# A change to a kernel

A Trainium2 kernel in Tile. Each change is traced through the code before it is run; then its result is given, and at the end why.

## The inputs

From the reference program:

~~~python
D_MODEL = 1024
BATCH = 1
SEQ = 2048
DEPTH = 1
DEC_BATCH = 8
DEC_SEQ = 8
PAST_LEN = 16384
PAGE_SIZE = 128
H_A = 8
DK_A = 128
DV_A = 128
QK_A = H_A * DK_A
D_A = H_A * DV_A
CHUNK = 64
D_B = 1024
CONV_W = 31
PLE_DIM = 256
EPS = 1e-6
SPLIT_SIZES = (QK_A, QK_A, D_A, D_A, D_B, D_B, D_B, D_MODEL, D_MODEL)
N_IN = sum(SPLIT_SIZES)
SPLIT_POINTS = tuple(int(v) for v in np.cumsum(SPLIT_SIZES)[:-1])
kernel_name = "hybrid_hgrn2_conformer_step"
_first_inputs = setup_inputs
_narrow_inputs = setup_inputs
~~~

The reference program's inputs, by name, type and shape:

~~~text
x_prompt: float32 [1, 2048, 1024]
x_sample: float32 [8, 8, 1024]
state_hgrn: float32 [1, 8, 8, 128, 128]
state_conv: float32 [1, 8, 30, 1024]
p_prompt: float32 [1, 1, 2048, 256]
p_sample: float32 [1, 8, 8, 256]
lb_param: float32 [1, 1024]
norm_mix: float32 [1, 1024]
w_in: float32 [1, 1024, 9216]
b_in: float32 [1, 9216]
gnorm_a: float32 [1, 1024]
w_br_a: float32 [1, 1024, 1024]
conv_w: float32 [1, 31, 1024]
conv_b: float32 [1, 1024]
ln_g: float32 [1, 1024]
ln_b: float32 [1, 1024]
w_br_b: float32 [1, 1024, 1024]
w_o: float32 [1, 1024, 1024]
w_ple: float32 [1, 256, 1024]
w_ple_gate: float32 [1, 1024, 1024]
norm_ple: float32 [1, 1024]
norm_final: float32 [1024]
~~~

## The kernel

This version passes the check below. Parts that the changes do not touch are left out, as marked.

~~~python
import bisect
from contextlib import ExitStack
import concourse.bass as bass
import concourse.tile as tile
from concourse import mybir
from concourse._compat import with_exitstack
from concourse.masks import make_identity
F32 = mybir.dt.float32
F32R = mybir.dt.float32r
I32 = mybir.dt.int32
AF = mybir.ActivationFunctionType
ALU = mybir.AluOpType
PSUM = bass.MemoryType.PSUM
DRAM = bass.MemoryType.DRAM
P = 128
KB = 8
D = 1024
NH = 8
SEQ = 2048
NS = 64
T = SEQ + NS
HALF = 1024
# ... lines 23 to 28 stand in the diff
def f32(ap):
    return ap.bitcast(F32)
@with_exitstack
def tile_hybrid_step(
    ctx: ExitStack,
    tc: tile.TileContext,
    x_prompt, x_sample, state_hgrn, state_conv, p_prompt, p_sample, lb_param, norm_mix,
    w_in, b_in, gnorm_a, w_br_a, conv_w, conv_b, ln_g, ln_b, w_br_b, w_o, w_ple,
    w_ple_gate, norm_ple, norm_final,
    y_p, y_s, nh_p, nc_p, nh_s, nc_s,
):
# ... lines 40 to 43 left out
    y_s2 = y_s.rearrange("b t d -> (b t) d")
    dram = ctx.enter_context(tc.tile_pool(name="dram", bufs=1, space=DRAM))
    g_dr = dram.tile([D, T], F32, name="g_dr")
    cv_dr = dram.tile([D, T], F32, name="cv_dr")
    zb_dr = dram.tile([D, T], F32, name="zb_dr")
    ma_dr = dram.tile([D, T], F32, name="ma_dr")
    mb_dr = dram.tile([D, T], F32, name="mb_dr")
    am_dr = dram.tile([D, T], F32, name="am_dr")
    mgh_dr = dram.tile([D, T], F32, name="mgh_dr")
    mgl_dr = dram.tile([D, T], F32, name="mgl_dr")
    const = ctx.enter_context(tc.tile_pool(name="const", bufs=1))
    xres = ctx.enter_context(tc.tile_pool(name="xres", bufs=1))
    st12 = ExitStack()
    wp = st12.enter_context(tc.tile_pool(name="wp", bufs=3, side="right"))
    stg = st12.enter_context(tc.tile_pool(name="stg", bufs=5, side="right"))
    ps_mm = st12.enter_context(tc.tile_pool(name="ps_mm", bufs=3, space=PSUM))
    st1 = ExitStack()
    c1 = st1.enter_context(tc.tile_pool(name="c1", bufs=1))
    h2 = st1.enter_context(tc.tile_pool(name="h2", bufs=2))
    h1 = st1.enter_context(tc.tile_pool(name="h1", bufs=1))
    xp = st1.enter_context(tc.tile_pool(name="xp", bufs=3))
    sm = st1.enter_context(tc.tile_pool(name="sm", bufs=4))
    ps_1 = st1.enter_context(tc.tile_pool(name="ps_1", bufs=1, space=PSUM))
    ident = const.tile([P, P], F32, name="ident")
    make_identity(nc, ident)
# ... lines 69 to 73 left out
    tr = ps_1.tile([P, G], F32, tag="tr", name="tr")
    nc.tensor.transpose(tr[:, 0:P], vrow, ident)
# ... lines 76 to 89 left out
    lbv = c1.tile([P, NH], F32, name="lbv")
    oml = c1.tile([P, NH], F32, name="oml")
    lbt = vcol[:, 72 + 8 * LBP:80 + 8 * LBP]
    lmx = c1.tile([P, NH], F32, name="lmx")
# ... lines 94 to 97 left out
    nc.vector.tensor_tensor(out=oml, in0=oml, in1=lbv, op=ALU.mult)
    nc.vector.tensor_copy(lmx, oml)
    nc.vector.tensor_tensor(out=lbv, in0=oml, in1=lmx, op=ALU.subtract)
    nc.vector.tensor_scalar(out=oml, in0=lbv, scalar1=-1.0, scalar2=1.0, op0=ALU.mult, op1=ALU.add)
    cw_r = xp.tile([CW, D], F32, tag="xt", name="cw_r", bufs=4)
    nc.sync.dma_start(out=cw_r, in_=conv_w[0])
    cw = c1.tile([P, KB, 32], F32, name="cw")
    tr = ps_1.tile([P, G], F32, tag="tr", name="tr")
    for j in range(KB):
        nc.tensor.transpose(tr[:, 32 * j:32 * j + CW], cw_r[:, P * j:P * (j + 1)], ident[0:CW, 0:CW])
    nc.vector.tensor_copy(cw[:, :, 0:CW], tr[:, 0:256].rearrange("p (j i) -> p j i", i=32)[:, :, 0:CW])
    dmask = c1.tile([P, 32], F32, name="dmask")
    nc.vector.tensor_reduce(
        out=dmask, in_=ident.rearrange("p (a t) -> p t a", t=32), axis=mybir.AxisListType.X, op=ALU.add)
    lmask = {}
    for h in (1, 2, 4, 8, 16):
        nb = 16 // h
        red = c1.tile([P, 16], F32, name="red", tag="red", bufs=2)
        nc.vector.tensor_reduce(
            out=red[:, 0:nb], in_=dmask.rearrange("p (b e i) -> p b e i", e=2, i=h)[:, :, 0, :],
            axis=mybir.AxisListType.X, op=ALU.add)
        m = c1.tile([P, 16], I32, name=f"lmask{h}")
        nc.vector.tensor_copy(
            m.rearrange("p (b i) -> p b i", i=h), red[:, 0:nb].unsqueeze(2).broadcast_to([P, nb, h]))
        lmask[h] = m
    smask = c1.tile([NS, 8], F32, name="smask")
    nc.vector.tensor_reduce(
        out=smask, in_=ident[0:NS, 0:NS].rearrange("p (b i) -> p b i", i=8), axis=mybir.AxisListType.X, op=ALU.add)
# ... lines 126 to 128 left out
    at = c1.tile([P, 4, P], F32, name="at")
    at_s = c1.tile([NS, NS], F32, name="at_s")
    qm = c1.tile([P, 8, NS], F32, name="qm")
    for t in (at, at_s, qm):
        nc.gpsimd.memset(t, 0.0)
    s_all = c1.tile([P, NH, P], F32, name="s_all")
    tails = c1.tile([P, NH, 30], F32, name="tails")
    nc.gpsimd.memset(tails, 0.0)
    d32p = ps_1.tile([P, 5, 96], F32, name="d32p")
    nc.vector.memset(d32p, 0.0)
    units = []
    clock = [0.0]
    class Unit:
        def __init__(self, n, block, xs, c0, evac, extra=0.0):
            self.n, self.block, self.xs, self.c0, self.evac = n, block, xs, c0, evac
            self.pre, self.post = [], []
            self.i = len(units)
            units.append(self)
            clock.append(clock[-1] + n / 512.0 + extra)
    blocks = []
    class Block:
        def __init__(self, src):
            self.src = src
            self.i = len(blocks)
            self.raw = self.hi = self.lo = None
            blocks.append(self)
    def load_raw(b):
        b.raw = wp.tile([P, KB, P], F32, tag="raw", name="raw", bufs=2)
        nc.sync.dma_start(out=b.raw, in_=b.src.rearrange("(k p) c -> p k c", p=P))
    def split_w(b):
        b.hi = wp.tile([P, KB, P], F32R, tag="whi", name="whi")
        b.lo = wp.tile([P, KB, P], F32R, tag="wlo", name="wlo")
        nc.scalar.activation(out=b.hi, in_=b.raw, func=AF.Copy)
        nc.vector.tensor_tensor(out=b.lo, in0=b.raw, in1=f32(b.hi), op=ALU.subtract)
        b.raw = None
    X = {}
    def x_alloc(slot, cap=None):
        cap = cap or (512, 576)[slot]
        X[slot] = (xres.tile([P, KB, cap], F32R, tag=f"x{slot}h", name=f"x{slot}h"),
                   xres.tile([P, KB, cap], F32R, tag=f"x{slot}l", name=f"x{slot}l"))
    xt = {}
    def x_load(b):
        n = P if b < 16 else NS
# ... lines 172 to 175 left out
    def x_norm(b):
        n = P if b < 16 else NS
# ... lines 178 to 183 left out
        nc.gpsimd.tensor_tensor(out=rs[0:n], in0=ss[0:n, 0:1], in1=ss[0:n, 1:2], op=ALU.add)
        nc.gpsimd.tensor_scalar(out=rs[0:n], in0=rs[0:n], scalar1=1.0 / D, scalar2=EPS, op0=ALU.mult, op1=ALU.add)
        nc.gpsimd.tensor_tensor(out=rs[0:n], in0=rs[0:n], in1=mhalf[0:n], op=ALU.pow)
        nc.vector.tensor_scalar(out=t[0:n], in0=t[0:n], scalar1=rs[0:n], scalar2=None, op0=ALU.mult)
    def x_transpose(slot, bs, pool_tags):
        xh, xl = X[slot]
        bs4 = [b for b in bs if b < 16]
        for k in range(KB):
# ... lines 192 to 194 left out
            for i, b in enumerate(bs4):
                nc.tensor.transpose(pt[:, P * i:P * (i + 1)], xt[b][:, P * k:P * (k + 1)], ident)
            nc.scalar.activation(out=xh[:, k, 0:n], in_=pt[:, 0:n], func=AF.Copy, scale=vc(NMIX, k))
            nc.vector.scalar_tensor_tensor(
                out=xl[:, k, 0:n], in0=pt[:, 0:n], scalar=vc(NMIX, k), in1=f32(xh[:, k, 0:n]),
                op0=ALU.mult, op1=ALU.subtract)
    def x_transpose_sample(slot, pool_tags):
        xh, xl = X[slot]
        pool, tag = pool_tags[0]
        pt = pool.tile([P, G], F32, tag=tag, name="xtr")
        for k in range(KB):
            nc.tensor.transpose(pt[:, NS * k:NS * (k + 1)], xt[16][0:NS, P * k:P * (k + 1)], ident[0:NS, 0:NS])
        for k in range(KB):
            nc.scalar.activation(out=xh[:, k, 512:576], in_=pt[:, NS * k:NS * (k + 1)], func=AF.Copy, scale=vc(NMIX, k))
            nc.vector.scalar_tensor_tensor(
# ... lines 210 to 215 stand in the diff
    class Hgrn:
        def __init__(self, j, tok0, smp):
            self.j, self.tok0, self.smp = j, tok0, smp
            self.n = 576 if smp else 512
            self.m = 5 if smp else 4
            self.kq = self.rp = self.v = self.za = None
        def alloc_kq(self):
# ... lines 223 to 239 left out
        def v_turn(self):
            self.v = h2.tile([P, 4, P], F32, tag="v", name="v")
            pt = ps_1.tile([P, G], F32, tag="tr", name="vtr")
            for c in range(4):
                nc.tensor.transpose(pt[:, P * c:P * (c + 1)], self.vt[:, P * c:P * (c + 1)], ident)
            nc.scalar.activation(out=self.v, in_=pt.rearrange("p (c d) -> p c d", c=4), func=AF.Copy)
        def v_turn_sample(self):
            self.vs = h1.tile([NS, P], F32, tag="vs", name="vs")
            pt = ps_1.tile([P, G], F32, tag="tr", name="vtr")
            nc.tensor.transpose(pt[0:NS, 0:P], self.vt[:, 512:576], ident)
            nc.scalar.activation(out=self.vs, in_=pt[0:NS, 0:P], func=AF.Copy)
            self.s0 = xp.tile([P, 8, P], F32, tag="xt", name="s0", bufs=4)
            nc.sync.dma_start(out=self.s0, in_=state_hgrn[0, :, self.j].rearrange("b k v -> k b v"))
            self.vm = xp.tile([NS, 8, P], F32, tag="xt", name="vm", bufs=4)
            nc.gpsimd.tensor_tensor(
                out=self.vm, in0=self.vs.unsqueeze(1).broadcast_to([NS, 8, P]),
                in1=smask.unsqueeze(2).broadcast_to([NS, 8, P]), op=ALU.mult)
        def prep(self):
            n, j = self.n, self.j
            f = self.rp[:, 1, 0:n]
            nc.vector.tensor_scalar(
                out=f, in0=f, scalar1=oml[:, j:j + 1], scalar2=lbv[:, j:j + 1], op0=ALU.mult, op1=ALU.add)
            nc.scalar.activation(out=self.kq[:, 0, 0:n], in_=f, func=AF.Identity, scale=-1.0, bias=1.0)
            nc.vector.tensor_scalar(out=f, in0=f, scalar1=1e-30, scalar2=None, op0=ALU.max)
        def grow(self, h):
# ... lines 265 to 268 left out
            nc.vector.tensor_tensor(out=io, in0=io, in1=tt, op=ALU.mult)
        def decay(self, h):
# ... lines 271 to 277 left out
            nc.vector.tensor_tensor(out=o, in0=a, in1=b, op=ALU.mult)
        def chunks(self, h):
            for c in range(4):
                yield c, 4
            if self.smp and h <= 4:
# ... lines 283 to 290 left out
        def mm_level(self, h):
            lv = lvl[h.bit_length() % 3]
            kk = self.kq if h == 1 else lv
            if h == 16:
                self.ab = ps_1.tile([P, 4, P], F32, tag="ab", name="ab")
# ... lines 296 to 311 left out
        def evac_diag(self):
            m = self.m
            self.d32 = h1.tile([P, 5, 32], F32, tag="d32", name="d32")
            nc.vector.tensor_tensor(
                out=self.d32[:, 0:m], in0=d32p[:, 0:m, 0:32], in1=dmask.unsqueeze(1).broadcast_to([P, m, 32]),
                op=ALU.mult)
# ... lines 318 to 326 left out
        def gather(self):
# ... lines 328 to 335 left out
            if self.smp:
# ... lines 337 to 339 left out
        def final(self):
            n = self.n
            nc.vector.tensor_tensor(
                out=self.kq[:, :, 0:n], in0=self.kq[:, :, 0:n], in1=self.rp[:, :, 0:n], op=ALU.mult)
            if self.smp:
                nc.vector.tensor_copy(
                    view(qm, 0, [[72, 8], [1, 8]]), self.kq[:, 1, 512:576].rearrange("p (b i) -> p b i", i=8))
        def k_turn(self):
            self.kt = h1.tile([P, 4, P], F32, tag="kt", name="kt")
            pt = ps_1.tile([P, G], F32, tag="tr", name="ktr")
            for c in range(4):
                nc.tensor.transpose(pt[:, P * c:P * (c + 1)], self.kq[:, 0, P * c:P * (c + 1)], ident)
            nc.scalar.activation(out=self.kt, in_=pt.rearrange("p (c d) -> p c d", c=4), func=AF.Copy)
        def k_turn_sample(self):
            self.kts = h1.tile([NS, P], F32, tag="kts", name="kts")
            pt = ps_1.tile([P, G], F32, tag="tr", name="ktr")
            nc.tensor.transpose(pt[0:NS, 0:P], self.kq[:, 0, 512:576], ident)
            nc.scalar.activation(out=self.kts, in_=pt[0:NS, 0:P], func=AF.Copy)
        def mm_kv(self):
            self.kv = ps_1.tile([P, 4, P], F32, tag="kv", name="kv")
            for c in range(4):
                nc.tensor.matmul(self.kv[:, c, :], lhsT=self.kt[:, c, :], rhs=self.v[:, c, :], start=True, stop=True)
        def chain(self):
            j = self.j
            prev = s_state.get(j)
            st = h2.tile([P, 4, P], F32, tag="st", name="st")
            self.s = [prev]
            for c in range(4):
                out = st[:, c, :]
                if c == 3 and self.tok0 == HALF - G:
                    out = s_all[:, j, :]
                if prev is None:
                    nc.vector.tensor_copy(out, self.kv[:, c, :])
                else:
                    nc.vector.scalar_tensor_tensor(
                        out=out, in0=prev, scalar=self.rp[:, 1, P * c + P - 1:P * c + P], in1=self.kv[:, c, :],
                        op0=ALU.mult, op1=ALU.add)
                prev = out
# ... lines 378 to 384 stand in the diff
                last = self.s[c] is None
                nc.tensor.matmul(self.o[:, c, :], lhsT=at[:, c, :], rhs=self.v[:, c, :], start=True, stop=last)
                if not last:
                    nc.tensor.matmul(
                        self.o[:, c, :], lhsT=self.kq[:, 1, P * c:P * (c + 1)], rhs=self.s[c], start=False, stop=True)
        def norm(self, o, n, m):
            ss = sm.tile([P, 4], F32, tag="oss", name="oss")
            on = h1.tile([P, 4, P], F32, tag="on", name="on")
# ... lines 393 to 395 left out
            nc.gpsimd.tensor_scalar(
                out=rs[0:n, 0:m], in0=ss[0:n, 0:m], scalar1=1.0 / P, scalar2=EPS, op0=ALU.mult, op1=ALU.add)
# ... lines 398 to 402 left out
        def norm_o(self):
            self.on = self.norm(self.o, P, 4)
        def turn_o(self):
            j, t0 = self.j, self.tok0
            pt = ps_1.tile([P, G], F32, tag="tr", name="otr")
            for c in range(4):
                nc.tensor.transpose(pt[:, P * c:P * (c + 1)], self.on[:, c, :], ident)
# ... lines 410 to 435 stand in the diff
            j = self.j
            pt = ps_1.tile([P, G], F32, tag="tr", name="otr")
            nc.tensor.transpose(pt[:, 0:NS], self.ons[0:NS, 0, :], ident[0:NS, 0:NS])
# ... lines 439 to 445 stand in the diff
            def put(t, *fns):
                for fn in fns:
                    at_time(t0 + t, fn, 0)
            put(0.0, self.prep)
            put(1.0, self.mm_diag)
            for i, h in enumerate((1, 2, 4, 8, 16, 32, 64)):
                put(0.75 * i, lambda h=h: self.decay(h), lambda h=h: self.grow(h))
                put(0.75 * i + 1.0, lambda h=h: self.mm_level(h))
            put(3.2, self.evac_diag, lambda: self.evac_level(1), lambda: self.evac_level(2))
            put(4.5, lambda: self.evac_level(4), lambda: self.evac_level(8))
            put(5.25, self.final)
            put(5.4, lambda: self.evac_level(16))
            put(6.25, self.k_turn)
            put(6.6, self.gather)
            put(7.25, self.mm_kv)
            put(8.2, self.chain)
            put(9.0, self.mm_o)
            put(9.9, self.norm_o)
# ... lines 464 to 473 stand in the diff
    u_prev = {}
    class Conv:
        def __init__(self, j, tok0, smp):
            self.j, self.tok0, self.smp = j, tok0, smp
            self.u = None
        def evac_gb(self, ps, n):
            self.sg = h1.tile([P, G], F32, tag="sg", name="sg")
            nc.scalar.activation(out=self.sg[:, 0:n], in_=ps[:, 0:n], func=AF.Sigmoid, bias=bias("gb", self.j))
        def evac_ga(self, ps, o, n):
            j = self.j
            if self.u is None:
                self.u = h2.tile([P, 30 + G], F32, tag="u", name="u")
                prev = u_prev.get(j)
                prev = tails[:, j, :] if prev is None else prev
                nc.scalar.activation(out=self.u[:, 0:30], in_=prev, func=AF.Copy)
                if self.smp:
                    self.us = h1.tile([P, 8, 38], F32, tag="us", name="us")
            a = min(n, G - o)
            nc.vector.scalar_tensor_tensor(
                out=self.u[:, 30 + o:30 + o + a], in0=ps[:, 0:a], scalar=bias("ga", j), in1=self.sg[:, 0:a],
                op0=ALU.add, op1=ALU.mult)
            if o + n >= G:
                u_prev[j] = self.u[:, G:G + 30]
                if self.tok0 + G == HALF:
                    nc.vector.tensor_copy(tails[:, j, :], self.u[:, G:G + 30])
                    u_prev[j] = None
            if n > a:
                nc.vector.scalar_tensor_tensor(
                    out=self.us[:, :, 30:38], in0=ps[:, a:n].rearrange("p (b i) -> p b i", i=8), scalar=bias("ga", j),
                    in1=self.sg[:, a:n].rearrange("p (b i) -> p b i", i=8), op0=ALU.add, op1=ALU.mult)
        def taps(self, i0, i1):
            j = self.j
            if i0 == 0:
                self.acc = h2.tile([P, G], F32, tag="acc", name="acc")
            for i in range(i0, i1):
                w = cw[:, j, i:i + 1]
                if i == 0:
                    nc.vector.tensor_scalar(
                        out=self.acc, in0=self.u[:, 0:G], scalar1=w, scalar2=vc(CB, j), op0=ALU.mult, op1=ALU.add)
                else:
# ... lines 514 to 520 stand in the diff
            for e in range(2):
                r = sm.tile([120, P], F32, tag="scr", name="scr", bufs=2)
                nc.sync.dma_start(
                    out=r, in_=state_conv[0, 4 * e:4 * e + 4, :, P * j:P * (j + 1)].rearrange("b r c -> (b r) c"))
                self.sc.append(r)
        def state_in(self):
            j = self.j
            for e in range(2):
                r = self.sc[e]
                pt = ps_1.tile([P, G], F32, tag="tr", name="sctr")
# ... lines 531 to 553 stand in the diff
                self.accs = h1.tile([P, 8, 8], F32, tag="accs", name="accs")
            for i in range(i0, i1):
                w = cw[:, j, i:i + 1]
                if i == 0:
                    nc.vector.tensor_scalar(
                        out=self.accs, in0=self.us[:, :, 0:8], scalar1=w, scalar2=vc(CB, j), op0=ALU.mult, op1=ALU.add)
                else:
# ... lines 561 to 587 stand in the diff
            c0 = UNIT_OF[kind] * D + P * j
            bl[kind] = Block(w_in[0][:, c0:c0 + P])
        hg = [Hgrn(j, hf * HALF + G * s, hf == 1 and s == 1) for s in range(2)]
        cv = [Conv(j, hf * HALF + G * s, hf == 1 and s == 1) for s in range(2)]
        def add(kind, part):
            s, t0, c0, n = part
            evac = {
# ... lines 595 to 598 left out
                "zb": lambda ps: spill(zb_dr, j, AF.Silu, "zb", ps, t0, n),
                "ma": lambda ps: spill(ma_dr, j, AF.Sigmoid, "ma", ps, t0, n),
                "mb": lambda ps: spill(mb_dr, j, AF.Sigmoid, "mb", ps, t0, n),
                "gb": lambda ps: cv[s].evac_gb(ps, n),
                "ga": lambda ps: cv[s].evac_ga(ps, c0, n),
# ... lines 604 to 610 left out
        t_q, t_v, t_u = {}, {}, {}
        for kind, part in seq:
            add(kind, part)
            {"q": t_q, "v": t_v, "f": {}}[kind][part[0]] = clock[-1]
        for kind in ("za", "zb"):
            for part in parts:
                add(kind, part)
        for part in parts:
            add("gb", part)
            add("ga", part)
            t_u[part[0]] = clock[-1]
        for kind in ("ma", "mb"):
            for part in parts:
# ... lines 624 to 632 stand in the diff
    class GLoad:
        def __init__(self, slot, t0, n):
            self.slot, self.t0, self.n = slot, t0, n
            self.parts = []
        def load(self, pool, tag, shape, bufs, k0, k1, o, n):
            t = pool.tile(shape, F32, tag=tag, name="gl", bufs=bufs)
            v = view(t, 0, [[shape[-1] if len(shape) == 3 else n, k1 - k0], [1, n]])
            t0 = self.t0 + o
            nc.sync.dma_start(out=v, in_=g_dr[P * k0:P * k1, t0:t0 + n].rearrange("(k p) t -> p k t", p=P))
            self.parts.append((v, k0, k1, o, n))
# ... lines 643 to 649 left out
                        out=xl[:, k, o:o + n], in0=v[:, k - k0, :], in1=f32(xh[:, k, o:o + n]), op=ALU.subtract)
    def evac_a(dm, t0, n):
        rows = slice(P * dm, P * (dm + 1))
        box = {}
        def pre():
            box["m"] = stg.tile([P, 576], F32, tag="st", name="mal")
            nc.sync.dma_start(out=box["m"][:, 0:n], in_=ma_dr[rows, t0:t0 + n])
# ... lines 657 to 663 stand in the diff
        box = {}
        def pre():
            box["m"] = stg.tile([P, 576], F32, tag="st", name="mbl")
            nc.sync.dma_start(out=box["m"][:, 0:n], in_=mb_dr[rows, t0:t0 + n])
            box["a"] = stg.tile([P, 576], F32, tag="st", name="aml")
            nc.sync.dma_start(out=box["a"][:, 0:n], in_=am_dr[rows, t0:t0 + n])
        def evac(ps):
            m, a = box["m"][:, 0:n], box["a"][:, 0:n]
            nc.vector.tensor_tensor(out=m, in0=ps[:, 0:n], in1=m, op=ALU.mult)
            nc.gpsimd.tensor_tensor(out=a, in0=m, in1=a, op=ALU.add)
            pool = late.get("pool") or p2["sb"]
            hi = pool.tile([P, G], F32R, tag="mh", name="mh", bufs=2)
# ... lines 676 to 683 stand in the diff
    first = {}
    for which, w, times, ev in (("a", w_br_a, t_a, evac_a), ("b", w_br_b, t_b, evac_b)):
        for hf in range(2):
            parts = halves[hf]
            times[hf] = clock[-1]
            first[which, hf] = len(units)
            for dm in range(KB):
                b = Block(w[0][:, P * dm:P * (dm + 1)])
                for s, t0, c0, n in parts:
                    pre, e = ev(dm, t0, n)
                    u = Unit(n, b, s, c0, e)
                    u.loads = pre
    t_end = clock[-1]
    p2 = {}
    def open_p2():
        st1.close()
        st2 = ExitStack()
        p2["st"] = st2
        p2["sb"] = st2.enter_context(tc.tile_pool(name="p2", bufs=1, reuse_waits="tile"))
        p2["ps"] = st2.enter_context(tc.tile_pool(name="p2ps", bufs=1, space=PSUM, reuse_waits="tile"))
    class LnGroup:
        def __init__(self, slot, t0, n):
            self.slot, self.t0, self.n = slot, t0, n
        def load(self):
            n, t0 = self.n, self.t0
            self.cv = p2["sb"].tile([P, KB, 320], F32, tag="cv", name="cv", bufs=6)
            nc.sync.dma_start(out=self.cv[:, :, 0:n], in_=cv_dr[:, t0:t0 + n].rearrange("(k p) t -> p k t", p=P))
        def mean(self):
            n = self.n
            self.sum = p2["sb"].tile([P, 320], F32, tag="sum", name="sum", bufs=2)
            nc.vector.tensor_reduce(
                out=self.sum[:, 0:n], in_=self.cv[:, :, 0:n].rearrange("p k t -> p t k"), axis=mybir.AxisListType.X,
                op=ALU.add)
        def mean_mm(self):
            n = self.n
            self.mu = p2["ps"].tile([P, 320], F32, tag="mu", name="mu")
            nc.tensor.matmul(self.mu[:, 0:n], lhsT=onest, rhs=self.sum[:, 0:n], start=True, stop=True)
        def center(self):
            n = self.n
            self.sum = p2["sb"].tile([P, 320], F32, tag="sum", name="sum", bufs=2)
            for k in range(KB):
                c = self.cv[:, k, 0:n]
                nc.vector.tensor_tensor(out=c, in0=c, in1=self.mu[:, 0:n], op=ALU.subtract)
                if k == 0:
                    nc.scalar.activation(out=self.sum[:, 0:n], in_=c, func=AF.Square)
                else:
                    sq = p2["sb"].tile([P, 320], F32, tag="sq", name="sq", bufs=3)
                    nc.scalar.activation(out=sq[:, 0:n], in_=c, func=AF.Square)
                    nc.gpsimd.tensor_tensor(out=self.sum[:, 0:n], in0=self.sum[:, 0:n], in1=sq[:, 0:n], op=ALU.add)
        def var_mm(self):
            n = self.n
            self.vr = p2["ps"].tile([P, 320], F32, tag="vr", name="vr")
            nc.tensor.matmul(self.vr[:, 0:n], lhsT=onest, rhs=self.sum[:, 0:n], start=True, stop=True)
        def rstd(self):
            n = self.n
# ... lines 739 to 753 stand in the diff
            o = self.t0 - (0, 512, 1024, 1536)[min(self.t0 // 512, 3)]
            for k in range(KB):
                c = self.cv[:, k, 0:n]
                nc.scalar.activation(out=xh[:, k, o:o + n], in_=c, func=AF.Copy)
                nc.vector.tensor_tensor(out=xl[:, k, o:o + n], in0=c, in1=f32(xh[:, k, o:o + n]), op=ALU.subtract)
    for b in (0, 1, 2, 3):
        x_load(b)
# ... lines 761 to 777 left out
    units[0].pre.append(norms((4, 5, 6, 7)))
    units[1].post.append(lambda: x_transpose(1, [4, 5, 6, 7], mmt))
    h1_first = next(u.i for u in units if u.block.i == 9 * NH)
# ... lines 781 to 795 left out
    units[h1_first - 7].pre.append(h1_pre)
    units[h1_first - 4].pre.append(norms((8, 9, 10, 11)))
    units[h1_first - 2].post.insert(0, h1_c)
    units[h1_first].pre.append(norms((12, 13, 14, 15)))
    units[h1_first + 1].post.insert(0, h1_d)
    units[h1_first + 3].post.insert(0, h1_s)
# ... lines 802 to 804 left out
    for k in (0, 2):
        at_time(te - 3, lambda k=k: ga[0].load(xp, "xt", [P, D], 4, k, k + 2, 0, G), 3)
    for tag, k in (("kq", 0), ("rp", 2)):
        at_time(te - 3, lambda tag=tag, k=k: ga[1].load(h2, tag, [P, 2, 576], 2, k, k + 2, 0, G), 3)
        at_time(te - 0.5, lambda tag=tag, k=k: ga[1].load(h2, tag, [P, 2, 576], 2, k + 4, k + 6, 0, G), 3)
    for k in range(4, KB):
        at_time(te - 3.1, lambda k=k: ga[0].load(stg, "st", [P, 576], 5, k, k + 1, 0, G), 3)
    cvt = dict(tag="cv", shape=[P, KB, 320], bufs=6, k0=0, k1=KB)
    for i, (g, o, n) in enumerate(((2, 0, 256), (2, 256, 256), (3, 0, 256), (3, 256, 320))):
        at_time(te + 7.5 + i, lambda g=g, o=o, n=n: ga[g].load(p2["sb"], o=o, n=n, **cvt), 3)
    units[fa0 - 3].post.append(ga[0].split)
    units[fa0 - 1].post.append(ga[1].split)
    units[fa1 - 2].post.append(ga[2].split)
    units[fa1 - 1].post.append(ga[3].split)
    late = {}
    def big_w(src, hi, lo, k, e, pool, n=G):
        r = pool.tile([P, G], F32, tag="bwr", name="bwr", bufs=2)
        nc.sync.dma_start(out=r, in_=src[P * k:P * (k + 1), G * e:G * (e + 1)])
        nc.scalar.activation(out=hi[:, k, 0:G], in_=r, func=AF.Copy)
        nc.vector.tensor_tensor(out=lo[:, k, 0:G], in0=r, in1=f32(hi[:, k, 0:G]), op=ALU.subtract)
    def open_p3():
        p2["st"].close()
        pool = ctx.enter_context(tc.tile_pool(name="p3w", bufs=1, reuse_waits="tile"))
        late["wo"] = [(pool.tile([P, KB, G], F32R, name=f"woh{e}"), pool.tile([P, KB, G], F32R, name=f"wol{e}"))
                    for e in range(2)]
        late["wp"] = (pool.tile([P, 2, D], F32R, name="wph"), pool.tile([P, 2, D], F32R, name="wpl"))
        late["pool"] = st12.enter_context(tc.tile_pool(name="p3r", bufs=1, side="right", reuse_waits="tile"))
    def load_wo(e, k):
        big_w(w_o[0], late["wo"][e][0], late["wo"][e][1], k, e, late["pool"])
    def load_wp(e, k):
        s = slice(G * e, G * (e + 1))
        big_w(w_ple[0], late["wp"][0][:, :, s], late["wp"][1][:, :, s], k, e, late["pool"])
    lns = [LnGroup(s, t0, n) for s, t0, n in (
        (0, 0, 256), (0, 256, 256), (1, 512, 256), (1, 768, 256),
# ... lines 839 to 845 stand in the diff
        ln_plan(lns[i], t_a[0] + (8.1, 9.6, 17.3, 19.3)[i])
        ln_plan(lns[4 + i], t_b[0] + (-9.3, -6.3, 0.6, 2.9)[i])
    def fill(slot, a, b):
        def go():
            x_alloc(slot)
            a.split()
            b.split()
        return go
    at_time(t_b[1] + 0.5, open_p3, 3)
    jobs = [lambda e=e, k=k: load_wo(e, k) for e in range(2) for k in range(KB)]
    jobs += [lambda e=e, k=k: load_wp(e, k) for e in range(2) for k in range(2)]
    for i, fn in enumerate(jobs):
        at_time(t_b[1] + 1.1 + 0.7 * i, fn, 3)
    units[fb0 - 3].post.append(fill(0, lns[0], lns[1]))
    units[fb0 - 1].post.append(fill(1, lns[2], lns[3]))
    units[fb1 - 2].post.append(fill(0, lns[4], lns[5]))
    units[fb1 - 1].post.append(fill(1, lns[6], lns[7]))
    slots = {}
    for t, prio, n, fn in todo:
        i = min(bisect.bisect_right(clock, t + 1e-6) - 1, len(units) - 1)
        slots.setdefault(i, []).append((prio, t, n, fn))
    uses = {}
    for u in units:
        uses.setdefault(u.block.i, []).append(u.i)
    for b in range(1, len(blocks)):
        i = uses[b - 1][0]
        if b >= 3:
            i = max(i, uses[b - 3][-1])
        slots.setdefault(i, []).append((1, 0.0, b, lambda b=b: split_w(blocks[b])))
# ... lines 875 to 880 stand in the diff
            u.loads()
        ps = ps_mm.tile([P, G], F32, tag="mm", name="mm")
        xh, xl = X[u.xs]
        sl = slice(u.c0, u.c0 + u.n)
        for k in range(KB):
            for w, x in ((u.block.hi, xh), (u.block.hi, xl), (u.block.lo, xh)):
                nc.tensor.matmul(
                    ps[:, 0:u.n], lhsT=w[:, k, :], rhs=x[:, k, sl],
                    start=(k == 0 and w is u.block.hi and x is xh), stop=(k == KB - 1 and w is u.block.lo))
        for _, _, _, fn in sorted(slots.get(i, []), key=lambda e: e[:3]):
            fn()
# ... lines 892 to 897 stand in the diff
    p3 = ctx.enter_context(tc.tile_pool(name="p3", bufs=2, reuse_waits="tile"))
    def gate_weights():
        for e in range(2):
            x_alloc(e, G)
            for k in range(KB):
                big_w(w_ple_gate[0], X[e][0], X[e][1], k, e, p3)
            wg[e] = X[e]
    nfin = p3.tile([P, D], F32, name="nfin", bufs=1)
    nc.sync.dma_start(out=nfin, in_=norm_final.rearrange("(a d) -> a d", a=1).broadcast_to([P, D]))
    def rstd(t, n):
# ... lines 908 to 912 left out
        nc.gpsimd.tensor_tensor(out=rs[0:n], in0=ss[0:n, 0:1], in1=ss[0:n, 1:2], op=ALU.add)
        nc.gpsimd.tensor_scalar(out=rs[0:n], in0=rs[0:n], scalar1=1.0 / D, scalar2=EPS, op0=ALU.mult, op1=ALU.add)
        nc.gpsimd.tensor_tensor(out=rs[0:n], in0=rs[0:n], in1=mhalf[0:n], op=ALU.pow)
        return rs
    class Out:
        def __init__(self, b):
            self.b = b
            self.n = P if b < 16 else NS
        def load(self):
            b, n = self.b, self.n
            self.mh = p3.tile([P, KB, P], F32R, tag="mgh", name="mgh")
            self.ml = p3.tile([P, KB, P], F32R, tag="mgl", name="mgl")
            for t, dr in ((self.mh, mgh_dr), (self.ml, mgl_dr)):
                nc.sync.dma_start(out=f32(t[:, :, 0:n]), in_=dr[:, b * P:b * P + n].rearrange("(k p) t -> p k t", p=P))
# ... lines 927 to 940 left out
        def out_proj(self):
            n = self.n
            for e in range(2):
                ps = self.gemm(self.mh, self.ml, wo[e], e, KB)
                h = self.h[0:n, e * G:(e + 1) * G]
                nc.vector.tensor_tensor(out=h, in0=ps[0:n], in1=h, op=ALU.add)
            rs = rstd(self.h, n)
            self.hs = p3.tile([P, D], F32, tag="hs", name="hs", bufs=1)
            nc.vector.tensor_scalar(out=self.hs[0:n], in0=self.h[0:n], scalar1=rs[0:n], scalar2=None, op0=ALU.mult)
        def turn(self):
            n = self.n
            self.th = p3.tile([P, KB, P], F32R, tag="th", name="th", bufs=1)
            self.tl = p3.tile([P, KB, P], F32R, tag="tl", name="tl", bufs=1)
            for e in range(2):
                pt = ps3.tile([P, 4, P], F32, tag="ps", name="pt")
                for i in range(4):
                    k = 4 * e + i
                    nc.tensor.transpose(pt[:, i, 0:n], self.hs[0:n, P * k:P * (k + 1)], ident[0:n, 0:n])
                for i in range(4):
                    k = 4 * e + i
                    nc.scalar.activation(out=self.th[:, k, 0:n], in_=pt[:, i, 0:n], func=AF.Copy, scale=vc(NPLE, k))
                    nc.vector.scalar_tensor_tensor(
                        out=self.tl[:, k, 0:n], in0=pt[:, i, 0:n], scalar=vc(NPLE, k), in1=f32(self.th[:, k, 0:n]),
                        op0=ALU.mult, op1=ALU.subtract)
# ... lines 965 to 967 left out
            for i in range(2):
                nc.tensor.transpose(pt[:, i, 0:n], self.p[0:n, P * i:P * (i + 1)], ident[0:n, 0:n])
# ... lines 970 to 972 left out
        def gate(self):
            n, b = self.n, self.b
            for e in range(2):
                pp = self.gemm(self.ph, self.pl, (wph, wpl), e, 2, slice(G * e, G * (e + 1)))
                pg = self.gemm(self.th, self.tl, wg[e], e, KB)
                g = p3.tile([P, G], F32, tag="g", name="g")
                nc.scalar.activation(out=g[0:n], in_=pg[0:n], func=AF.Sigmoid)
                nc.vector.tensor_tensor(out=g[0:n], in0=pp[0:n], in1=g[0:n], op=ALU.mult)
                h = self.h[0:n, e * G:(e + 1) * G]
                nc.vector.tensor_tensor(out=h, in0=g[0:n], in1=h, op=ALU.add)
# ... lines 983 to 989 stand in the diff
    outs[0].out_proj()
    gate_weights()
    for b in range(17):
        outs[b].turn()
        if b + 1 < 17:
            outs[b + 1].out_proj()
        if b + 2 < 17:
            outs[b + 2].load()
# ... lines 998 to 1003 left out
def kernel(**inputs):
# ... lines 1005 to 1011 left out
    for name in _INS:
        a = _np.ascontiguousarray(inputs[name])
        arrays[f"in_{name}_dram"] = a
        args.append(nc.dram_tensor(f"in_{name}_dram", a.shape, _mybir.dt.from_np(a.dtype), kind="ExternalInput").ap())
    for i, (shape, dtype) in enumerate(_OUTS):
        dt = _mybir.dt.from_np(_np.dtype(dtype))
        args.append(nc.dram_tensor(f"out_{i}_dram", shape, dt, kind="ExternalOutput").ap())
# ... lines 1019 to 1022 left out
~~~

## The check

Each version is built for the chip and then run in the instruction-level simulator with its race detector on. The run must end, and the outputs must be finite and agree with the reference within bounds. A version can fail by a data race, a semaphore race, a deadlock, NaN or inf, wrong values, a read of memory that it has not written, or a refusal by the build. The simulator fills memory that was never written with NaN and refuses most reads of bytes that still belong to an earlier tile. Tile gives a tile its slot at its first write; tiles of one tag take their slots in the order in which the code first writes them, while other ready work may be reordered; a deadlock over slots is found when the kernel is built.

## Change 1, to the kernel above

~~~diff
--- before.py
+++ after.py
@@ -23,6 +23,7 @@
 G = 512
 CW = 31
 EPS = 1e-6
+TAP_RATIO = 2.2
 UNIT_OF = {"q": 0, "f": 1, "v": 2, "za": 3, "ga": 4, "gb": 5, "zb": 6, "ma": 7, "mb": 8}
 def view(t, off, dims):
     return bass.AP(t.tensor, t.offset + off, [list(t.ap[0])] + [list(d) for d in dims])
@@ -210,6 +211,19 @@
                 out=xl[:, k, 512:576], in0=pt[:, NS * k:NS * (k + 1)], scalar=vc(NMIX, k),
                 in1=f32(xh[:, k, 512:576]), op0=ALU.mult, op1=ALU.subtract)
     todo = []
+    pend = []
+    now = [0]
+    def store(out, in_, lag=0):
+        if lag:
+            pend.append((now[0] + lag, out, in_))
+        else:
+            nc.scalar.dma_start(out=out, in_=in_)
+    def flush(i):
+        keep = [e for e in pend if e[0] > i]
+        for e in pend:
+            if e[0] <= i:
+                nc.scalar.dma_start(out=e[1], in_=e[2])
+        pend[:] = keep
     def at_time(t, fn, prio=2):
         todo.append((t, prio, len(todo), fn))
     s_state = {}
@@ -378,7 +392,7 @@
                 self.s.append(prev)
             s_state[j] = prev
             if self.tok0 + G == SEQ:
-                nc.sync.dma_start(out=nh_p[0, 0, j], in_=prev)
+                store(nh_p[0, 0, j], prev, 1)
         def mm_o(self):
             self.o = ps_1.tile([P, 4, P], F32, tag="o", name="o")
             for c in range(4):
@@ -410,26 +424,25 @@
             g = stg.tile([P, 576], F32, tag="st", name="gst")
             nc.vector.scalar_tensor_tensor(
                 out=g[:, 0:G], in0=pt, scalar=vc(GNA, j), in1=self.za[:, 0:G], op0=ALU.mult, op1=ALU.mult)
-            nc.sync.dma_start(out=g_dr[P * j:P * (j + 1), t0:t0 + G], in_=g[:, 0:G])
+            store(g_dr[P * j:P * (j + 1), t0:t0 + G], g[:, 0:G], 1)
         def sample_o(self):
             self.os = ps_1.tile([P, 4, P], F32, tag="o", name="os")
             o = self.os[0:NS, 0, :]
             nc.tensor.matmul(o, lhsT=at_s, rhs=self.vs, start=True, stop=False)
             for b in range(8):
                 nc.tensor.matmul(o, lhsT=qm[:, b, :], rhs=self.s0[:, b, :], start=False, stop=(b == 7))
-        def sample_state(self):
-            j = self.j
+        def sample_decay(self):
             dl = self.rp[:, 1, 512:576].rearrange("p (b i) -> p b i", i=8)[:, :, 7:8]
-            for e in range(2):
-                kv = ps_1.tile([P, 4, P], F32, tag="kv", name="kvs")
-                nc.tensor.matmul(
-                    kv.rearrange("p b v -> p (b v)"), lhsT=self.kts,
-                    rhs=self.vm[:, 4 * e:4 * e + 4, :].rearrange("p b v -> p (b v)"), start=True, stop=True)
-                s0 = self.s0[:, 4 * e:4 * e + 4, :]
-                nc.vector.tensor_tensor(
-                    out=s0, in0=s0, in1=dl[:, 4 * e:4 * e + 4, :].broadcast_to([P, 4, P]), op=ALU.mult)
-                nc.vector.tensor_tensor(out=s0, in0=s0, in1=kv, op=ALU.add)
-            nc.sync.dma_start(out=nh_s[0, :, j].rearrange("b k v -> k b v"), in_=self.s0)
+            nc.gpsimd.tensor_tensor(out=self.s0, in0=self.s0, in1=dl.broadcast_to([P, 8, P]), op=ALU.mult)
+        def sample_state(self, e):
+            kv = ps_1.tile([P, 4, P], F32, tag="kv", name="kvs")
+            nc.tensor.matmul(
+                kv.rearrange("p b v -> p (b v)"), lhsT=self.kts,
+                rhs=self.vm[:, 4 * e:4 * e + 4, :].rearrange("p b v -> p (b v)"), start=True, stop=True)
+            s0 = self.s0[:, 4 * e:4 * e + 4, :]
+            nc.vector.tensor_tensor(out=s0, in0=s0, in1=kv, op=ALU.add)
+            if e:
+                store(nh_s[0, :, self.j].rearrange("b k v -> k b v"), self.s0, 1)
         def sample_norm(self):
             self.ons = self.norm(self.os, NS, 1)
         def sample_turn(self):
@@ -439,7 +452,7 @@
             g = stg.tile([P, 576], F32, tag="st", name="gst")
             nc.vector.scalar_tensor_tensor(
                 out=g[:, 0:NS], in0=pt[:, 0:NS], scalar=vc(GNA, j), in1=self.za[:, 512:576], op0=ALU.mult, op1=ALU.mult)
-            nc.sync.dma_start(out=g_dr[P * j:P * (j + 1), SEQ:T], in_=g[:, 0:NS])
+            store(g_dr[P * j:P * (j + 1), SEQ:T], g[:, 0:NS], 1)
         def plan(self, t0, tv):
             smp = self.smp
             ev = []
@@ -464,10 +477,12 @@
             put(11.2, self.turn_o)
             if smp:
                 put(6.3, self.k_turn_sample)
-                put(7.7, self.sample_o)
+                put(7.5, self.sample_o)
                 put(8.3, self.sample_norm)
                 put(9.5, self.sample_turn)
-                put(8.8, self.sample_state)
+                put(8.0, self.sample_decay)
+                put(9.2, lambda: self.sample_state(0))
+                put(9.9, lambda: self.sample_state(1))
             at_time(tv, self.v_turn)
             if self.smp:
                 at_time(tv + 1.0, self.v_turn_sample)
@@ -514,7 +529,7 @@
                     nc.vector.scalar_tensor_tensor(
                         out=self.acc, in0=self.u[:, i:i + G], scalar=w, in1=self.acc, op0=ALU.mult, op1=ALU.add)
             if i1 == CW:
-                nc.sync.dma_start(out=cv_dr[P * j:P * (j + 1), self.tok0:self.tok0 + G], in_=self.acc)
+                store(cv_dr[P * j:P * (j + 1), self.tok0:self.tok0 + G], self.acc, 1)
         def state_load(self):
             j = self.j
             self.sc = []
@@ -531,23 +546,28 @@
                 nc.tensor.transpose(pt[:, 0:120], r, ident[0:120, 0:120])
                 nc.scalar.activation(
                     out=self.us[:, 4 * e:4 * e + 4, 0:30], in_=pt[:, 0:120].rearrange("p (b r) -> p b r", r=30), func=AF.Copy)
-        def state_out(self):
-            j = self.j
+        def state_copy(self):
+            self.so = []
             for e in range(2):
                 c = sm.tile([P, 120], F32, tag="sco", name="sco", bufs=2)
                 nc.scalar.activation(
                     out=c.rearrange("p (b r) -> p b r", r=30), in_=self.us[:, 4 * e:4 * e + 4, 8:38], func=AF.Copy)
+                self.so.append(c)
+        def state_out(self):
+            j = self.j
+            for e in range(2):
                 pt = ps_1.tile([P, G], F32, tag="tr", name="sctr")
-                nc.tensor.transpose(pt[0:120, 0:P], c, ident)
+                nc.tensor.transpose(pt[0:120, 0:P], self.so[e], ident)
                 r = sm.tile([120, P], F32, tag="scr", name="scr", bufs=2)
                 nc.scalar.activation(out=r, in_=pt[0:120, 0:P], func=AF.Copy)
-                nc.sync.dma_start(
-                    out=nc_s[0, 4 * e:4 * e + 4, :, P * j:P * (j + 1)].rearrange("b r c -> (b r) c"), in_=r)
+                store(nc_s[0, 4 * e:4 * e + 4, :, P * j:P * (j + 1)].rearrange("b r c -> (b r) c"), r)
+        def tail_out(self):
+            j = self.j
             pt = ps_1.tile([P, G], F32, tag="tr", name="sctr")
             nc.tensor.transpose(pt[0:30, 0:P], self.u[:, G:G + 30], ident)
             r = sm.tile([120, P], F32, tag="scr", name="scr", bufs=2)
             nc.scalar.activation(out=r[0:30], in_=pt[0:30, 0:P], func=AF.Copy)
-            nc.sync.dma_start(out=nc_p[0, 0, :, P * j:P * (j + 1)], in_=r[0:30])
+            store(nc_p[0, 0, :, P * j:P * (j + 1)], r[0:30])
         def sample_taps(self, i0, i1):
             j = self.j
             if i0 == 0:
@@ -561,27 +581,40 @@
                     nc.vector.scalar_tensor_tensor(
                         out=self.accs, in0=self.us[:, :, i:i + 8], scalar=w, in1=self.accs, op0=ALU.mult, op1=ALU.add)
             if i1 == CW:
-                nc.sync.dma_start(
-                    out=cv_dr[P * j:P * (j + 1), SEQ:T], in_=self.accs.rearrange("p b i -> p (b i)"))
-        def plan(self, t0, n=9):
-            cuts = [CW * i // n for i in range(n + 1)]
-            for i in range(n):
-                at_time(t0 + i * 0.98, lambda a=cuts[i], b=cuts[i + 1]: self.taps(a, b))
-            if self.smp:
-                at_time(t0 - 1.5, self.state_load)
-                at_time(t0, self.state_in)
-                at_time(t0 + 2, self.state_out)
-                for i in range(4):
-                    at_time(t0 + 3 + i, lambda a=8 * i, b=min(8 * i + 8, CW): self.sample_taps(a, b))
+                store(cv_dr[P * j:P * (j + 1), SEQ:T], self.accs.rearrange("p b i -> p (b i)"), 1)
+        def plan_state(self, t0):
+            at_time(t0 - 1.5, self.state_load)
+            at_time(t0, self.state_in)
+            at_time(t0 + 1, self.state_copy)
+            at_time(t0 + 2, self.state_out)
+            at_time(t0 + 3, self.tail_out)
+            for i in range(4):
+                at_time(t0 + 2 + i, lambda a=8 * i, b=min(8 * i + 8, CW): self.sample_taps(a, b))
+    def plan_taps(convs, t0, t1, weight):
+        step = 0.05
+        n = int((t1 - t0) / step)
+        ws = [weight(t0 + step * i) for i in range(n)]
+        total = sum(ws)
+        jobs = [(c, i) for c in convs for i in range(CW)]
+        acc, k = 0.0, 0
+        for i in range(n):
+            acc += ws[i]
+            while k < len(jobs) and acc >= total * (k + 0.5) / len(jobs):
+                c, tap = jobs[k]
+                at_time(t0 + step * i, lambda c=c, tap=tap: c.taps(tap, tap + 1))
+                k += 1
+        for c, tap in jobs[k:]:
+            at_time(t1, lambda c=c, tap=tap: c.taps(tap, tap + 1))
     def spill(dr, j, func, kind, ps, t0, n):
         s = stg.tile([P, 576], F32, tag="st", name="sp")
         nc.scalar.activation(out=s[:, 0:n], in_=ps[:, 0:n], func=func, bias=bias(kind, j))
-        nc.sync.dma_start(out=dr[P * j:P * (j + 1), t0:t0 + n], in_=s[:, 0:n])
+        store(dr[P * j:P * (j + 1), t0:t0 + n], s[:, 0:n])
     halves = [
         [(0, 0, 0, 512), (1, 512, 0, 512)],
         [(0, 1024, 0, 512), (1, 1536, 0, 256), (1, 1792, 256, 320)],
     ]
     def plan_head(hf, j):
+        base = clock[-1]
         parts = halves[hf]
         bl = {}
         for kind in ("f", "q", "v", "za", "zb", "gb", "ga", "ma", "mb"):
@@ -624,9 +657,15 @@
                 add(kind, part)
         hg[0].plan(t_q[0] + 0.1, t_v[0] + 0.1)
         hg[1].plan(max(t_q[0] + 6.2, t_q[1] + 0.1), t_v[1] + 0.1)
-        n = 5 if (hf, j) == (1, NH - 1) else 9
-        cv[0].plan(t_u[0] + 0.1, n)
-        cv[1].plan(max(t_u[0] + n + 0.1, t_u[1] + 0.1), n)
+        a, b, end = t_q[0], t_q[0] + 11.5, clock[-1]
+        length = end - base
+        if (hf, j) == (1, NH - 1):
+            plan_taps(cv, t_u[0] + 0.1, t_u[0] + 11.0, lambda t: 1.0)
+        else:
+            plan_taps(cv, t_u[0] + 0.1, t_u[0] + length - 0.1,
+                      lambda t: 1.0 if t < b or a + length < t < b + length else TAP_RATIO)
+        if hf == 1:
+            cv[1].plan_state(t_u[1] + 0.1)
     for hf in range(2):
         for j in range(NH):
             plan_head(hf, j)
@@ -657,7 +696,7 @@
         def evac(ps):
             s = stg.tile([P, 576], F32, tag="st", name="ams")
             nc.vector.tensor_tensor(out=s[:, 0:n], in0=ps[:, 0:n], in1=box["m"][:, 0:n], op=ALU.mult)
-            nc.sync.dma_start(out=am_dr[rows, t0:t0 + n], in_=s[:, 0:n])
+            store(am_dr[rows, t0:t0 + n], s[:, 0:n], 1)
         return pre, evac
     def evac_b(dm, t0, n):
         rows = slice(P * dm, P * (dm + 1))
@@ -676,8 +715,8 @@
             lo = pool.tile([P, G], F32R, tag="ml", name="ml", bufs=2)
             nc.scalar.activation(out=hi[:, 0:n], in_=a, func=AF.Copy)
             nc.vector.tensor_tensor(out=lo[:, 0:n], in0=a, in1=f32(hi[:, 0:n]), op=ALU.subtract)
-            nc.sync.dma_start(out=mgh_dr[rows, t0:t0 + n], in_=f32(hi[:, 0:n]))
-            nc.sync.dma_start(out=mgl_dr[rows, t0:t0 + n], in_=f32(lo[:, 0:n]))
+            store(mgh_dr[rows, t0:t0 + n], f32(hi[:, 0:n]))
+            store(mgl_dr[rows, t0:t0 + n], f32(lo[:, 0:n]), 1)
         return pre, evac
     t_a = [None, None]
     t_b = [None, None]
@@ -739,15 +778,17 @@
             self.rs = p2["sb"].tile([P, 320], F32, tag="rs", name="rs", bufs=2)
             nc.scalar.activation(out=self.rs[:, 0:n], in_=self.vr[:, 0:n], func=AF.Sqrt, bias=epst)
             nc.vector.reciprocal(out=self.rs[:, 0:n], in_=self.rs[:, 0:n])
+        def load_z(self):
+            n, t0 = self.n, self.t0
+            self.z = p2["sb"].tile([P, KB, 320], F32, tag="zb", name="zb")
+            nc.sync.dma_start(out=self.z[:, :, 0:n], in_=zb_dr[:, t0:t0 + n].rearrange("(k p) t -> p k t", p=P))
         def scale(self):
-            n, t0 = self.n, self.t0
+            n = self.n
             for k in range(KB):
-                z = p2["sb"].tile([P, 320], F32, tag="zb", name="zb", bufs=3)
-                nc.sync.dma_start(out=z[:, 0:n], in_=zb_dr[P * k:P * (k + 1), t0:t0 + n])
                 c = self.cv[:, k, 0:n]
                 nc.vector.tensor_tensor(out=c, in0=c, in1=self.rs[:, 0:n], op=ALU.mult)
                 nc.scalar.activation(out=c, in_=c, func=AF.Silu, scale=vc(LNG, k), bias=vc(LNB, k))
-                nc.gpsimd.tensor_tensor(out=c, in0=c, in1=z[:, 0:n], op=ALU.mult)
+                nc.gpsimd.tensor_tensor(out=c, in0=c, in1=self.z[:, k, 0:n], op=ALU.mult)
         def split(self):
             n = self.n
             xh, xl = X[self.slot]
@@ -839,7 +880,7 @@
         (0, 1024, 256), (0, 1280, 256), (1, 1536, 256), (1, 1792, 320))]
     at_time(t_a[0] + 6.5, open_p2, 4)
     def ln_plan(g, t0):
-        for dt, fn in ((0, g.load), (2, g.mean), (3.1, g.mean_mm), (4.1, g.center), (6.6, g.var_mm), (7.5, g.rstd),
+        for dt, fn in ((0, g.load), (2, g.mean), (3.1, g.mean_mm), (4.1, g.center), (6.6, g.var_mm), (6.0, g.load_z), (7.5, g.rstd),
                        (9, g.scale)):
             at_time(t0 + dt, fn)
     for i in range(4):
@@ -875,6 +916,7 @@
         if b + 2 < len(blocks):
             slots[i].append((1, 0.5, b, lambda b=b: load_raw(blocks[b + 2])))
     for i, u in enumerate(units):
+        now[0] = i
         for fn in u.pre:
             fn()
         if getattr(u, "loads", None):
@@ -892,6 +934,8 @@
         for fn in u.post:
             fn()
         u.evac(ps)
+        flush(i)
+    flush(len(units))
     st12.close()
     wo, wg, (wph, wpl) = late["wo"], [None, None], late["wp"]
     ps3 = ctx.enter_context(tc.tile_pool(name="ps3", bufs=8, space=PSUM, reuse_waits="tile"))
@@ -983,7 +1027,7 @@
             rs = rstd(self.h, n)
             nc.vector.scalar_tensor_tensor(
                 out=self.h[0:n], in0=self.h[0:n], scalar=rs[0:n], in1=nfin[0:n], op0=ALU.mult, op1=ALU.mult)
-            nc.sync.dma_start(out=y_p[0, b * P:(b + 1) * P, :] if b < 16 else y_s2, in_=self.h[0:n])
+            nc.scalar.dma_start(out=y_p[0, b * P:(b + 1) * P, :] if b < 16 else y_s2, in_=self.h[0:n])
     outs = [Out(b) for b in range(17)]
     outs[0].load()
     outs[1].load()
~~~

### Trace

1. Hunks in diff order.
- Adds `TAP_RATIO`.
- Adds `store`/`flush`: DMA writes move to the scalar queue, some one unit late.
- `chain`: `nh_p` store, lag 1. `turn_o`, `sample_turn`: `g_dr` stores from `stg`, lag 1.
- `sample_state` splits into a gpsimd decay and two `kv` halves; the store of `s0` has lag 1. New plan times.
- `taps`: `cv_dr` store from `acc`, lag 1. `state_out` becomes `state_copy`, `state_out`, `tail_out` (`sco`, `scr`, `tr`).
- `sample_taps`: store of `accs`, lag 1. `plan_state` and `plan_taps` replace `plan`.
- `spill`: lag 0. `am_dr`: lag 1. `mgh_dr`: lag 0; `mgl_dr`: lag 1.
- `load_z`: one `[P, 8, 320]` tile, tag `zb`, pool bufs 1, instead of three `[P, 320]` tiles.
- Main loop sets `now`, calls `flush(i)` after `u.evac(ps)`, and flushes before `st12.close()`. `y` stores move to scalar.

2. Lag arithmetic. A store called in unit i enters `pend` with i+1. `flush(i)` keeps `e[0] > i`, so it goes out at the end of unit i+1. One from the last unit carries `len(units)`, and `flush(len(units))` emits it before `st12.close()`. Nothing is lost.

3. Is any DRAM buffer read in code before its late store?
- `cv_dr`: the last head's taps end by `t_u[0] + 11.0`. After `t_u[0]` come 2.25 clocks of gb/ga and 4.25 of ma/mb, so `t_a[0]` is about `t_u[0] + 6.5` where the omitted lines add no extra. The last store comes near `t_a[0] + 6`; the first `LnGroup.load` is at `t_a[0] + 8.1`, and covers tokens 0 to 255.
- `g_dr`: `ga[0]` and `ga[1]` read tokens 0 to 1023, stored a half earlier; `ga[2]` and `ga[3]` load from `te + 7.5`, while the last `turn_o` comes near `te + 1` if `te` is that same point.
- `am_dr`: hf 0 dm 0 is written 40 units before branch b reads it. The `mgl_dr` reads follow the loop.
All stores precede their loads in code, so Tile has the true dependency to track.

4. Is `acc` or `u` overwritten before the longer tap plan ends? For hf 0, a head is 18 units; taps run from `t_u[0] + 0.1` to `t_u[0] + 17.9`. The last falls in the slots of the next head's ga unit, ahead of `u.evac(ps)` that writes a new `u`. At the hf 0 to hf 1 change, the next `t_u[0]` is later still (12.625 against 12 past its base). `cv[1]` starts at half the weight: some 7 clocks after `t_u[0]`, later than `t_u[1]` at +2 or +2.25. For the last head it is +5.5. Each job is one tap, 0 to 30 in order; the leftover loop catches a rounding tail. `acc` is written at tap 0 first.

5. Sample state. `sample_o` at 7.5 reads the undecayed `s0`; `sample_decay` at 8.0 is later in code and writes it in place; the halves add `kv` at 9.2 and 9.9. `chain` reads the earlier `kv` at 8.2. `decay` and `grow` end by 4.5, so `dl` is final. The gpsimd operands `s0` and `rp` are SBUF fp32, which it may read. The product then sum equals the old arithmetic. `os` in tag `o` is read by `sample_norm` at 8.3 before `mm_o` at 9.0.

6. Conv state. Both `us` parts are written before `state_copy` at `t_u[1] + 1.1`: columns 0 to 29 by `state_in` at +0.1, 30 to 37 by the last ga evac. Two `sco` tiles stand in two slots until `state_out`. `scr` has two slots: the loads are consumed by `state_in` before `state_out` writes. `tail_out` reads `u` at +3.1, before the next head.

7. `zb` with one slot. Group 0: `load_z` at 14.1, `scale` at 17.1. Group 1: `load_z` at 15.6, ahead of that scale. Can the second load hold the sync queue while an evac needs a later load? The slot is given at the first write, and other ready work may be reordered; the scale of group 0 needs `z0`, `cv` and `rs`, none of which comes from the blocked load. Groups 2 and 3 (23.3, 26.3; 25.3, 28.3) are alike. No cycle is shown.

8. SBUF in the p2 phase, bytes per partition: `xres` 2·16384 + 2·18432 = 69632; `wp` 8·4096 = 32768; `stg` 5·2304 = 11520; p2: `cv` 61440, `zb` 10240, `sum`/`sq`/`rs` 7·1280 = 8960, `mh`/`ml` 8192, together 88832. The sum is 202752, some 10 KB under the Trainium skill's about 208 KiB (212992), with a small `const` to add. It fits.

9. Pool closings. `open_p2` closes `st1` at `t_a[0] + 6.5`; the last `acc` store goes out at the end of the unit before. `open_p3` at `t_b[1] + 0.5` runs in unit fb1. In unit fb1-1, `lo` came from `p2["sb"]`, and its `mgl_dr` store waits in `pend` with fb1, so it is emitted after `p2["st"].close()` and after fb1's evac writes `mh` in `p3r`. Does that overwrite `lo` first? p2 may reach the low end of `p3r`. Releases are generated after tracing, one per tile, depending on all accessors; the new pools have `reuse_waits="tile"`, so a new tile over those bytes waits for that release and the store with it. The store needs only `lo`, so it can go ahead. How the builder treats an access traced after its pool's close is not printed; this stays the open point.

10. Engines. DMA from ACT is HWDGE like SP, by the Trainium skill's DMA page; `f32` bitcasts keep source and destination dtype equal, so no cast. Tile orders each DMA by semaphore.

11. Forecast: the version most likely passes. The riskiest access is the late `store(mgl_dr[rows, t0:t0 + n], f32(lo[:, 0:n]), 1)` across `p2["st"].close()`, covered by the release that counts all accessors and by `reuse_waits="tile"`. If that does not cover it, the failure is a read of another tile's bytes or a race.

Verdict before the run: it passes the check (chance of passing: 62 in 100).

### Result

The version deadlocked.

~~~text
DeadlockException: Deadlock detected!
Tile zb_20343 (needed by I-20344, InstDMACopy from kernel.py::784) is waiting for a slot of tag 'zb' (without tag= or offset=, a tile's tag is its name) of pool 'p2' (bufs=1); all of that tag's slots are held by zb_20272.
Tile mm_20511 (needed by I-20512, InstMatmult from kernel.py::929) is waiting for a slot of tag 'mm' (without tag= or offset=, a tile's tag is its name) of pool 'ps_mm' (bufs=3); all of that tag's slots are held by mm_20384, mm_20422, mm_20481.
If the tiles on a line above must be live at the same time, raise bufs= for their tag or give some of them another tag.
  line 1063, in kernel: with _tile.TileContext(nc) as tc:
~~~

## Trying a fix

`zb` has one slot: `zb_20272` holds it and `load_z` waits for it with `zb_20343`. Groups 0 and 1 fit: group 1's `load_z` comes at 9.6 + 6.0 = 15.6, before group 0's `scale` at 17.1. Its sync DMA stands ahead of the next units' `mal` loads; their evacs stand ahead of `scale` on the vector queue and hold the `mm` tiles. The ring is closed, and `mm_20511` thus has no slot. The hoisted load set it off. Two slots would cost 10240 bytes, all that step 8 leaves, before `const`. So each `load_z` must follow the previous `scale`: offset 8 does that for all eight groups. The same slip: `open_p3` may place `mh` over `lo` before `lo`'s late store is traced; a flush first cures it.

~~~diff
--- before.py
+++ after.py
@@ -865,4 +865,5 @@
         nc.vector.tensor_tensor(out=lo[:, k, 0:G], in0=r, in1=f32(hi[:, k, 0:G]), op=ALU.subtract)
     def open_p3():
+        flush(len(units))
         p2["st"].close()
         pool = ctx.enter_context(tc.tile_pool(name="p3w", bufs=1, reuse_waits="tile"))
@@ -881,5 +882,5 @@
     at_time(t_a[0] + 6.5, open_p2, 4)
     def ln_plan(g, t0):
-        for dt, fn in ((0, g.load), (2, g.mean), (3.1, g.mean_mm), (4.1, g.center), (6.6, g.var_mm), (6.0, g.load_z), (7.5, g.rstd),
+        for dt, fn in ((0, g.load), (2, g.mean), (3.1, g.mean_mm), (4.1, g.center), (6.6, g.var_mm), (8, g.load_z), (7.5, g.rstd),
                        (9, g.scale)):
             at_time(t0 + dt, fn)
~~~

The tight pairs become 17.6 after 17.1, 27.3 after 26.3, 1.7 after -0.3 and 10.9 after 9.6, so the slot's last reader is always traced before the next load. Each load still precedes its own `scale` by 1. The flush emits the pending `mgl_dr` store while its pool is open. No bytes are added. Left over is a fault that the build did not reach, in the late stores; the version should pass. Chance of passing: 83 in 100.

The patched version passed the check.

The run confirms that offset 8 frees `zb` in time and that the patch cures the deadlock for the check; the patched version was not run on a chip. The lead of `load_z` over its own `scale` drops from 3 to 1. The added flush gives up the lag of the stores still pending there. No run tested it alone, and the overlap of `mh` with `lo` was a guess, resting on the left-out size of `const`. One sentence of the fix says too much: of the evacs behind the stalled load, only that of the unit at `t_a[0]` + 16 stands ahead of `scale`, which is traced at 17.1, before the evac of its own unit. `open_p2` closes `st1` with no such flush.

## Why change 1 failed

The rule that decides: slots of a tag pass in code order, so a tile that must wait for a slot has to stand in the code after the last access of that slot's holder, or at least hold up nothing that this access needs. It comes from the check's text and the message.

Before the change each `z` load stood inside `scale`, and with three slots it waited only for a gpsimd product earlier in the code.

On a chip. The build stops while the instructions are being ordered, so no program exists and nothing reaches a chip.

The trace in hindsight. Step 7 went wrong. It asked the right question and wrote the right times, then closed with "the scale of group 0 needs `z0`, `cv` and `rs`, none of which comes from the blocked load." That listed data operands only. It leaned on "other ready work may be reordered"; an evacuation that waits on a load behind the stalled one is not ready, and it stands ahead of `scale` in the code. That the scheduler kept `scale` behind it is inferred from the deadlock; the message names only the two tags.

The printed code showed the missing links: `nc.sync.dma_start(out=box["m"][:, 0:n], in_=ma_dr[rows, t0:t0 + n])` shares the queue with `load_z`, and the evacuation that reads `box["m"]` shares `nc.vector` with `scale`.

Step 7 also stopped at groups 2 and 3. Groups 6 and 7 overlap (`t_b[0]` + 8.9 against + 9.6), and 4 and 5 tie at `t_b[0]` - 0.3. The open point of step 9 is not what the message reports, and the run does not settle it, since the patched version flushes before that close. Its "The store needs only `lo`, so it can go ahead" has the same gap: the late store is traced on `nc.scalar` after the activation that writes `mh`, so if `mh` lay over `lo` and that queue kept its order, the two would wait for each other.

To carry over. When a load is hoisted out of its consumer, find the tile whose slot it will take (with one slot, the previous tile of the tag), and compare its planned time with the time of that tile's last reader. If it comes first, follow the other loads on its queue to see whether that reader stands behind them.
